# A change to a kernel

A Trainium2 kernel in raw Bass. Each change is traced through the code before it is run; then its result is given, and at the end why.

## The inputs

From the reference program:

~~~python
D_MODEL = 1024
BATCH = 1
SEQ = 256
DEPTH = 1
DEC_BATCH = 8
DEC_SEQ = 4
PAST_LEN = 256
PAGE_SIZE = 128
HEAD_DIM = 64
MIX_WIDTH = D_MODEL
SB_WIDTH = MIX_WIDTH // 2
NSA_WIDTH = MIX_WIDTH - SB_WIDTH
H_SB = SB_WIDTH // HEAD_DIM
H_NSA = NSA_WIDTH // HEAD_DIM
KV_GROUPS = 2
HPG = H_NSA // KV_GROUPS
COMP_BLOCK = 32
COMP_STRIDE = 16
COMP_HID = 128
SEL_BLOCK = 64
TOP_N = 8
WINDOW = 512
Q_BLOCK = 128
PEER_HEADS = 8
N_KEYS = 128
N_EXPERTS = N_KEYS * N_KEYS
PEER_TOPK = 16
D_KEY = 256
TOK_CHUNK = 256
ALPHA = (2.0 * DEPTH) ** 0.25
BETA = (8.0 * DEPTH) ** -0.25
LN_EPS = 1e-5
NEG = -1e30
FORCE = 1e4
SCALE = HEAD_DIM ** -0.5
OFF_SBKV = SB_WIDTH
OFF_QB = 3 * SB_WIDTH
OFF_NSAKV = OFF_QB + NSA_WIDTH
OFF_WIN = OFF_NSAKV + 4 * KV_GROUPS * HEAD_DIM
OFF_GATE = OFF_WIN + 2 * KV_GROUPS * HEAD_DIM
IN_COLS = OFF_GATE + 3 * H_NSA
kernel_name = 'hybrid_stickbreak_nsa_peer_step'
_drawn_inputs = setup_inputs
def setup_inputs(seed: int = 0) -> dict:
    key = jax.random.key(seed)
    ks = jax.random.split(key, 20)
    nrm = lambda k, shape, scale: jax.random.normal(k, shape, jnp.float32) * scale
    n_pages = PAST_LEN // PAGE_SIZE
    n_used = DEC_BATCH * n_pages
    n_pool = n_used + max(1, n_used // 4)
    win_buf = min(WINDOW, PAST_LEN)
    page_table = jax.random.permutation(ks[0], n_pool)[:n_used].reshape(DEC_BATCH, n_pages).astype(jnp.int32)
    return {
        'x_prompt': nrm(ks[1], (BATCH, SEQ, D_MODEL), 1.0),
        'x_sample': nrm(ks[2], (DEC_BATCH, DEC_SEQ, D_MODEL), 1.0),
        'cache_sb_kv': nrm(ks[3], (DEPTH, n_pool, PAGE_SIZE, 2, H_SB, HEAD_DIM), 1.0),
        'cache_nsa_kv': nrm(ks[4], (DEPTH, n_pool, PAGE_SIZE, 4, KV_GROUPS, HEAD_DIM), 1.0),
        'cache_win_kv': nrm(ks[5], (DEPTH, DEC_BATCH, win_buf, 2, KV_GROUPS, HEAD_DIM), 1.0),
        'page_table': page_table,
        'w_in': nrm(ks[6], (DEPTH, D_MODEL, IN_COLS), D_MODEL ** -0.5),
        'cmp_pe': nrm(ks[7], (DEPTH, 2, COMP_BLOCK, HEAD_DIM), 0.1),
        'cmp_w1': nrm(ks[8], (DEPTH, 2, COMP_BLOCK, HEAD_DIM, COMP_HID), (COMP_BLOCK * HEAD_DIM) ** -0.5),
        'cmp_w2': nrm(ks[9], (DEPTH, 2, COMP_HID, HEAD_DIM), COMP_HID ** -0.5),
        'mix_norm_g': 1.0 + nrm(ks[10], (DEPTH, MIX_WIDTH), 0.02),
        'w_out': nrm(ks[11], (DEPTH, MIX_WIDTH, D_MODEL), BETA * MIX_WIDTH ** -0.5),
        'ln1_g': 1.0 + nrm(ks[12], (DEPTH, D_MODEL), 0.02),
        'ln1_b': nrm(ks[13], (DEPTH, D_MODEL), 0.02),
        'peer_w_q': nrm(ks[14], (DEPTH, D_MODEL, PEER_HEADS * D_KEY), D_MODEL ** -0.5),
        'peer_sub_keys': nrm(ks[15], (DEPTH, PEER_HEADS, 2, N_KEYS, D_KEY // 2), (D_KEY // 2) ** -0.5),
        'peer_u': nrm(ks[16], (DEPTH, N_EXPERTS, D_MODEL), D_MODEL ** -0.5),
        'peer_v': nrm(ks[17], (DEPTH, N_EXPERTS, D_MODEL), BETA),
        'ln2_g': 1.0 + nrm(ks[18], (DEPTH, D_MODEL), 0.02),
        'ln2_b': nrm(ks[19], (DEPTH, D_MODEL), 0.02),
    }
def setup_inputs(seed=0):
    import zlib
    import numpy as np
    out = dict(_drawn_inputs(seed))
    spreads = {}
    factors = {}
    for name, (base, spread) in spreads.items():
        noise = np.random.default_rng([zlib.crc32(name.encode()), seed]).standard_normal(out[name].shape)
        drawn = base * np.exp(spread * noise) if base else spread * noise
        out[name] = __import__('jax').numpy.asarray(drawn.astype(out[name].dtype))
    for name, factor in factors.items():
        out[name] = (out[name] * factor).astype(out[name].dtype)
    return out
~~~

## The kernel

This version passes the check below. Parts that the changes do not touch are left out, as marked.

~~~python
from contextlib import ExitStack
import numpy as np
import concourse.bass as bass
from concourse import mybir
F32 = mybir.dt.float32
F32R = mybir.dt.float32r
BF16 = mybir.dt.bfloat16
I32 = mybir.dt.int32
U32 = mybir.dt.uint32
ALU = mybir.AluOpType
ACT = mybir.ActivationFunctionType
AX = mybir.AxisListType.X
D = 1024
KD = D // 128
# ... lines 15 to 17 left out
T = TP + NB * TS
TOK = [(0, 128), (128, 128), (256, 32)]
PAST = 256
# ... lines 21 to 29 left out
KA, VA, QB, CK, SK, SV, WK, WV, GT = 4, 8, 12, 16, 18, 19, 20, 21, 22
# ... lines 31 to 37 left out
def constants():
# ... lines 39 to 43 left out
    c["negones"] = -np.ones((128, 128))
    c["ones"] = np.ones((128, 128))
# ... lines 46 to 63 left out
    tab = np.zeros((128, 2, PAST + 32))
    slope = np.array(SLOPES)[rh][:, None]
    for w in range(2):
        b = w * 4 + R // 32
        tab[:, w, :PAST] = -slope * (PAST + rt[:, None] - np.arange(PAST)[None, :])
        nb, nt = np.arange(32) // 4, np.arange(32) % 4
        ok = (nb[None, :] == b[:, None]) & (nt[None, :] <= rt[:, None])
        tab[:, w, PAST:] = np.where(ok, -slope * (rt[:, None] - nt[None, :]), -BIG)
    c["stab"] = tab.reshape(128, -1)
    c["sctab"] = -slope * (PAST + rt[:, None] - cpos[None, :])
# ... lines 74 to 89 left out
    last = ["ident", "ones", "iota", "rowoff", "rowlen"]
# ... lines 91 to 97 left out
NLIVE = sum(CONST[n][1] for n in ("ident", "ones", "iota", "rowoff", "rowlen"))
def trunk(nc, xT, w_in, w_gate, w_out, w_q, keysT, uT, v, w1, pe_cmp, w2, vecs, cache_sb, cache_nsa,
# ... lines 100 to 102 left out
    with ctx:
# ... lines 104 to 118 left out
        vec = at("vec", [128, 5, KD], bump(5 * KD))
# ... lines 120 to 137 left out
        sqb = kvs[:, 0:KD, 512:512 + T]
# ... lines 139 to 143 left out
        o_hi = at("o_hi", [128, KD, T], o, F32R)
        o_lo = at("o_lo", [128, KD, T], o + KD * T, F32R)
# ... lines 146 to 148 left out
        spb = at("spb", [128, 2, 2, PAST + 32], o + VA * T)
        srow = at("srow", [128, T], o)
        rrow = at("rrow", [128, T], o + T)
        o += ZT * T
        oT = at("oT", [128, KD, T], o)
# ... lines 154 to 230 left out
        ps = ctx.enter_context(nc.psum_tensor("ps", [128, 8, 512], F32))
        def k(name, rows=128):
            a, n = CONST[name]
            return con[0:rows, a:a + n]
        def sem(name):
            return ctx.enter_context(nc.semaphore(name))
        con_in, small_in, pt_in, cmp_in, nsk_in, win_in, keys_in = map(
            sem, ("con_in", "small_in", "pt_in", "cmp_in", "nsk_in", "win_in", "keys_in"))
        x_in = [sem(f"x_in{q}") for q in range(4)]
        kv_in = [sem(f"kv_in{q}") for q in range(4)]
        x_h, x_l, o_h, o_l = map(sem, ("x_h", "x_l", "o_h", "o_l"))
        full = [sem(f"ring_full{r}") for r in range(4)]
        gate_mm, z_sb, v_mm, v_sb, gate_sb, q_ready, cmp_ready, zero_done = map(sem, (
            "gate_mm", "z_sb", "v_mm", "v_sb", "gate_sb", "q_ready", "cmp_ready", "zero_done"))
        pe_zero, ch_mm, ch_sb, ckv_mm, ckv_sb = map(sem, ("pe_zero", "ch_mm", "ch_sb", "ckv_mm", "ckv_sb"))
        sb_qk, sb_zc, sb_ln, sb_sp, sb_tri, sb_arg, sb_w, sb_pv, sb_o = map(sem, (
            "sb_qk", "sb_zc", "sb_ln", "sb_sp", "sb_tri", "sb_arg", "sb_w", "sb_pv", "sb_o"))
        ss_half, ss_qk, ss_ln, ss_sp, ss_tri, ss_arg, ss_w, ss_pv, ss_o = map(sem, (
            "ss_half", "ss_qk", "ss_ln", "ss_sp", "ss_tri", "ss_arg", "ss_w", "ss_pv", "ss_o"))
# ... lines 250 to 257 stand in the diff
            "ln_mm", "ln_c", "ln_sq", "ln_v", "ln_sd", "ln_g", "ln_h"))
        h_h, h_l, q_sb, s_mm, s_sb = map(sem, ("h_h", "h_l", "q_sb", "s_mm", "s_sb"))
        part_hi, w_mm = map(sem, ("part_hi", "w_mm"))
        part_lo = [sem(f"part_lo{r}") for r in range(4)]
        rt_exp_in, rt_exp, rt_pick, rt_t, rt_slot = map(sem, ("rt_exp_in", "rt_exp", "rt_pick", "rt_t", "rt_slot"))
        u_act, one_ready, g_mm, g_sb = map(sem, ("u_act", "one_ready", "g_mm", "g_sb"))
        spill = [sem(f"spill{r}") for r in range(2)]
        a_full = [sem(f"a_full{r}") for r in range(4)]
        y_mul, y_h, y_l, h_sum = map(sem, ("y_mul", "y_h", "y_l", "h_sum"))
        dve_link, act_link = map(sem, ("dve_link", "act_link"))
        out_y, out_kv, out_win = map(sem, ("out_y", "out_kv", "out_win"))
        N_IN, N_OUT, N_Q = GT, KD, 16
        AT_OUT, AT_Q = N_IN, N_IN + N_OUT
# ... lines 271 to 275 left out
        def place(n):
            return n % 4 if n < AT_U + U_ALONE else 4 + n % 2
        block = ctx.enter_context(nc.Block())
        @block.sync
        def _(sp):
            def load(n, src):
                if n >= 4:
                    sp.wait_ge(part_lo[n % 4], 2 * (n // 4))
                sp.dma_start(ring[:, n % 4, :], src).then_inc(full[n % 4], 16)
            load(0, w_in[0])
            for q in range(4):
# ... lines 287 to 293 stand in the diff
                load(AT_OUT + n, w_out[n])
            for n in range(N_Q):
                load(AT_Q + n, w_q[n])
            tile = lambda t, i, r: t[bass.ds(4 * i + r, 1)].rearrange("a p c -> (a p) c")
            def store(r, act_done, dst):
                sp.wait_ge(u_act, act_done)
                sp.dma_start(dst, u_out[:, r % 2, :]).then_inc(spill[r % 2], 16)
            for n in range(8):
                load(AT_U + n, uT[n])
# ... lines 303 to 327 left out
            for c in range(0, KD, 2):
                sp.wait_ge(ln_h, c + 2)
                sp.dma_start(y_out[:, c:c + 2, :], sqb[:, c:c + 2, :]).then_inc(out_y, 16)
# ... lines 331 to 334 left out
        def _(pool):
# ... lines 336 to 342 left out
            pool.dma_start(vec[:, :, :], vecs).then_inc(small_in, 16)
# ... lines 344 to 358 left out
            pool.dma_start(win_out[:, 0:PAST - TS, :], win_rows[:, TS:PAST, :]).then_inc(out_win, 16)
            pool.wait_ge(z_sb, 4 + ZT)
# ... lines 361 to 363 left out
            pool.dma_start(win_out[:, PAST - TS:PAST, 0:128], knat[:, :]).then_inc(out_win, 16)
            pool.dma_start(win_out[:, PAST - TS:PAST, 128:256], vnat[0:32, 2, 5, :]).then_inc(out_win, 16)
# ... lines 366 to 370 left out
        def _(pe):
            mm = nc.tensor.matmul
            ident = k("ident")
            pe.sem_inc(g_mm, 2)
# ... lines 375 to 380 left out
            def project(slot, x, bank, lows, between=lambda kd: None, kds=range(KD), x_low=None):
                for kd in kds:
                    if x_low is not None:
                        pe.wait_ge(x_low, kd + 1)
                    if kd % 4 == 0:
                        pe.wait_ge(lows[0], lows[1 + kd // 4])
                    ins = parts(slot, x[0][:, kd, :], x[1][:, kd, :], kd, bank, kd == 0, kd == KD - 1)
                    if kd % 4 == 3:
                        ins.then_inc(w_mm, 1)
                    between(kd)
            def halves(i, n):
                return part_lo[n % 4], 2 * i + (2 * (n // 4) + 1), 2 * i + (2 * (n // 4) + 2)
            x_parts, o_parts, h_parts = (x_hi, x_lo), (o_hi, o_lo), (h_hi, h_lo)
            with pe.Fori(0, 5) as i:
                for r in range(4):
                    pe.wait_ge(z_sb, 4 * i + r + 1)
                    project(r, x_parts, r, halves(i, r), x_low=None if r else x_l)
            for c in range(20, N_IN):
                pe.wait_ge(z_sb, c + 1)
                project(c % 4, x_parts, c % 4, halves(0, c))
            pe.wait_ge(small_in, 16 * 4)
            pe.wait_ge(z_sb, GT + 1)
# ... lines 403 to 406 left out
            pe.wait_ge(z_sb, 4 + ZT)
# ... lines 408 to 500 left out
            def ns_scores(br, keys_of):
                for b in range(NB):
                    rows = slice(b % 4 * 32, b % 4 * 32 + 32)
                    out = ps[rows, NS[br][b // 4], 0:PAST]
                    mm(out, qbd_b[:, b, :], keys_of(b), start=True, stop=True)
                for w in range(2):
                    ins = mm(ps[:, NS[br][w], PAST:PAST + 32], qbd_b[:, 4 * w:4 * w + 4, :],
# ... lines 508 to 527 left out
            ns_scores(1, lambda b: winkv[:, b, 0:PAST]).then_inc(ns_qk, 1)
# ... lines 529 to 536 left out
            def np_scores(n):
# ... lines 538 to 541 left out
                elif n == 0:
                    pe.wait_ge(ns_s, 1)
# ... lines 544 to 572 left out
                ins.then_inc(np_pv, 1)
            def ss_values(n):
                hp = n // 2
                if n % 2 == 0:
                    mm(ps[:, 7, hp * 64:(hp + 1) * 64], vnat[0:32, 2, hp, :], wb[0:32, 512 + hp * 64:576 + hp * 64],
                       start=True, stop=False)
                for b in range(n % 2 * 4, n % 2 * 4 + 4):
                    for p in range(2):
                        c = hp * 64 + b * 8
                        ins = mm(ps[:, 7, c:c + 8], kvs[:, 2 * b + p, 512 + hp * 128:640 + hp * 128],
# ... lines 583 to 598 stand in the diff
            pe.wait_ge(np_s, 8)
            for w in range(2):
                for br in range(2):
                    for p in range(2):
                        nc.tensor.transpose(ps[:, 2 + br, p * 256 + w * 128:p * 256 + (w + 1) * 128],
                                            spb[:, br, w, p * 128:(p + 1) * 128], ident)
                    nc.tensor.transpose(ps[0:32, 0, br * 256 + w * 128:br * 256 + (w + 1) * 128],
# ... lines 606 to 611 stand in the diff
                for br in range(2):
                    mm(ps[:, 4 + w, 0:128], ptns[:, br, w * 128:(w + 1) * 128], vnat[0:32, 2, 4 + br, :],
                       start=br == 0, stop=False)
                for b in range(4 * w, 4 * w + 4):
                    out = ps[b % 4 * 32:b % 4 * 32 + 32, 4 + w, 0:128]
                    for p in range(2):
                        c = slice(p * 256 + b * 32, p * 256 + (b + 1) * 32)
                        mm(out, ptss[:, 0, c], nsk[:, 2 * b + p, 128:256], start=False, stop=False)
# ... lines 620 to 639 stand in the diff
            def norm_sums(n, x):
                for c in range(KD):
                    pe.wait_ge(m_pre, KD * n + c + 1)
                    ins = mm(ps[:, 0, 0:T], k("ones"), x[:, c, :], start=c == 0, stop=c == KD - 1)
                ins.then_inc(ln_mm, 1)
                for c in range(KD):
                    pe.wait_ge(ln_sq, KD * n + c + 1)
                    ins = mm(ps[:, 1, 0:T], k("ones"), sqb[:, c, :], start=c == 0, stop=c == KD - 1)
                ins.then_inc(ln_v, 1)
            norm_sums(0, xTs)
# ... lines 650 to 656 left out
            for c in range(2):
                project((AT_Q + c) % 4, h_parts, c, halves(0, AT_Q + c), x_low=h_l)
            pe.wait_ge(keys_in, 16)
            with pe.Fori(0, 3) as i:
                for r in range(4):
                    scores(r, keys[:, bass.ds(4 * i + r, 1), :], 4 * i + (4 + r + 1), 4 * i + r + 1)
                    pe.wait_ge(q_sb, 4 * i + r + 3)
                    project((AT_Q + r + 2) % 4, h_parts, (r + 2) % 4, halves(i, AT_Q + r + 2))
            for c in (12, 13):
                scores(c % 4, keys[:, c, :], 4 + c + 1, c + 1)
                project((AT_Q + c + 2) % 4, h_parts, (c + 2) % 4, halves(0, AT_Q + c + 2))
            for r in range(4):
# ... lines 669 to 672 left out
                project((AT_U + r) % 4, h_parts, r, halves(0, AT_U + r))
            def experts_up(first, last):
                with pe.Fori(first, last) as i:
                    for r in range(4):
                        pe.wait_ge(u_act, 4 * i + r + 1)
                        project((AT_U + r) % 4, h_parts, r, halves(i, AT_U + r))
# ... lines 679 to 687 left out
            with pe.Fori(0, T // 32) as i:
                for r in range(4):
# ... lines 690 to 702 left out
                    project(4 + r % 2, h_parts, r, halves(i, AT_U + U_ALONE + r), pair)
# ... lines 704 to 713 left out
            for r in range(4):
                experts_down(r, halves(0, AT_V + r), r + 1, r == 0, False)
            with pe.Fori(1, NE // 4 - 1) as i:
                for r in range(4):
                    experts_down(r, halves(i, AT_V + r), 4 * i + r + 1, False, False)
            for r in range(4):
                experts_down(r, halves(0, AT_V + NE - 4 + r), NE - 3 + r, False, r == 3)
            norm_sums(1, yT)
        @block.scalar
        def _(act):
            A = nc.scalar.activation
            done = [0]
            def link(ins):
                done[0] += 1
                ins.then_inc(act_link, 1)
                act.wait_ge(act_link, done[0])
            def high(ring_slot, arrived, slot, half=None, used=None):
                act.wait_ge(full[ring_slot], arrived)
                if used is not None:
                    act.wait_ge(w_mm, used)
                x = slice(0, D) if half is None else slice(half * D // 2, (half + 1) * D // 2)
# ... lines 735 to 747 stand in the diff
                    nc.scalar.copy(zT[:, bass.ds(4 * i + r, 1), :], ps[:, r:r + 1, 0:T]).then_inc(z_sb, 1)
                    high(r, 16 * i + 32, r)
            for c in range(16, N_IN):
                act.wait_ge(w_mm, 2 * (c + 1))
                nc.scalar.copy(zT[:, c, :], ps[:, c % 4, 0:T]).then_inc(z_sb, 1)
                if c + 4 < N_IN:
                    high_of(c + 4)
            act.wait_ge(gate_mm, 1)
            nc.scalar.copy(zT[0:24, GT, :], ps[0:24, 2, 0:T]).then_inc(z_sb, 1)
            for tt, (t0, n) in enumerate(TOK):
                a, b = (4, 6, 0)[tt], (5, 7, 1)[tt]
                act.wait_ge(v_mm, tt + 1)
                nc.scalar.copy(vnat[0:n, tt, 0:4, :], ps[0:n, a, :].rearrange("p (a b) -> p a b", b=128))
                nc.scalar.copy(vnat[0:n, tt, 4:6, :], ps[0:n, b, 0:256].rearrange("p (a b) -> p a b", b=128))
                if tt == 2:
                    nc.scalar.copy(knat[:, :], ps[0:n, b, 256:384])
                A(gnat[0:n, tt, :], ps[0:n, b, 384:408], ACT.Exp, scale=-1.0).then_inc(v_sb, 1)
            def sb_soft(h):
# ... lines 766 to 769 left out
                nc.scalar.copy(zb[:, x], ps[:, 1 + h % 2, 0:384])
                ins = A(lb[:, x], ps[:, 1 + h % 2, 0:384], ACT.Abs)
                ins.then_inc(sb_zc, 1)
                act.wait_ge(sb_zc, h + 1)
                link(A(lb[:, x], lb[:, x], ACT.Exp, scale=-1.0))
                A(lb[:, x], lb[:, x], ACT.Ln, bias=1.0).then_inc(sb_ln, 1)
            def sb_exp(h):
# ... lines 777 to 780 left out
                A(wb[:, x], ab[:, x], ACT.Exp).then_inc(sb_w, 1)
            def hidden(j):
                act.wait_ge(ch_mm, j + 1)
                link(nc.scalar.copy(cb[:, j:j + 1], ps[:, 5 + j, 2 * NSEQ * NC_:2 * NSEQ * NC_ + 1]))
                A(hdn[:, j, :], ps[:, 5 + j, 0:2 * NSEQ * NC_], ACT.Gelu_apprx_tanh,
# ... lines 786 to 791 left out
            nc.scalar.copy(ckT[:, :, :], ps[:, 7, 0:NSEQ * NC_].rearrange("p (s n) -> p s n", n=NC_)).then_inc(ckv_sb, 1)
            act.wait_ge(ckv_mm, 2)
            for m in range(3):
                w = min(4, NSEQ - 4 * m)
                ins = nc.scalar.copy(cv[:, 4 * m:4 * m + w, :],
# ... lines 797 to 806 left out
            for rows, c, b in parts:
                w = c.stop - c.start
                nc.scalar.copy(zb[rows, c], ps[rows, b, 0:w])
                link(A(lb[rows, c], ps[rows, b, 0:w], ACT.Abs))
            for rows, c, b in parts:
                link(A(lb[rows, c], lb[rows, c], ACT.Exp, scale=-1.0))
            for rows, c, b in parts:
                ins = A(lb[rows, c], lb[rows, c], ACT.Ln, bias=1.0)
            ins.then_inc(ss_ln, 1)
            act.wait_ge(nc_s, 1)
            A(sc_[:, :, :], sc_[:, :, :], ACT.Exp).then_inc(nc_e, 1)
            act.wait_ge(ss_arg, 1)
            act.wait_ge(sb_pv, 8)
            for rows, c, b in parts:
                ins = A(wb[rows, c], ab[rows, c], ACT.Exp)
            ins.then_inc(ss_w, 1)
            act.wait_ge(nc_t, 1)
            for m in range(4):
                ins = nc.scalar.copy(ptc[:, 2 * m:2 * m + 2, :], ps[0:NC_, 3 + m, :].rearrange("p (h t) -> p h t", t=256))
            ins.then_inc(nc_pt, 1)
            def np_exp(n):
                act.wait_ge(np_s, n + 1)
                x = (n % 2) * 16
                for br in range(2):
                    for tt, c in enumerate((slice(0, 128), slice(128, 384))):
                        y = x + 2 * br + tt
                        ins = A(pb[:, n % 2, br, c], pb[:, n % 2, br, c], ACT.Exp, bias=sm[:, y:y + 1],
# ... lines 834 to 836 left out
            for n in range(8):
                if n + 1 < 8:
                    np_exp(n + 1)
                if n == 1:
                    act.wait_ge(ns_s, 1)
                    for w in range(2):
                        for br in range(2):
                            y = 64 + 2 * br + w
                            A(spb[:, br, w, :], spb[:, br, w, :], ACT.Exp, bias=sm[:, y:y + 1], accum_out=sm[:, y + 8:y + 9])
                        y = 64 + 4 + w
                        ins = A(ssc[:, w, :], ssc[:, w, :], ACT.Exp, bias=sm[:, y:y + 1], accum_out=sm[:, y + 8:y + 9])
                    ins.then_inc(ns_e, 1)
                act.wait_ge(np_t, n + 1)
# ... lines 850 to 875 stand in the diff
                act.wait_ge(rm_on, c + 1)
                nc.scalar.copy(o_hi[:, c, :], oT[:, c, :]).then_inc(o_h, 1)
            for n in range(AT_OUT, AT_Q):
                high_of(n + 4, 2 * AT_OUT + 4 + n - AT_OUT + 1 if n < AT_OUT + 4 else 2 * (n + 1))
            def norm_act(n, x, b, out, done):
                for c in range(KD):
                    act.wait_ge(ln_c, KD * n + c + 1)
                    A(sqb[:, c, :], x[:, c, :], ACT.Square).then_inc(ln_sq, 1)
                act.wait_ge(ln_sd, 2 * n + 1)
                A(srow[:, :], srow[:, :], ACT.Sqrt).then_inc(ln_sd, 1)
                for c in range(KD):
                    act.wait_ge(ln_g, KD * n + c + 1)
                    A(out[:, c, :], x[:, c, :], ACT.Identity, bias=vec[:, b, c:c + 1]).then_inc(done, 1)
# ... lines 889 to 891 left out
            act.sem_inc(q_sb, 4)
            act.sem_inc(s_sb, 4)
            def scores_out(c):
                act.wait_ge(s_mm, c + 1)
                nc.scalar.copy(sT[:, 0:2, c, :], ps[:, 4 + c % 4, 0:256].rearrange("p (t k) -> p t k", k=128))
                nc.scalar.copy(sT[0:32, 2, c, :], ps[0:32, 4 + c % 4, 256:384]).then_inc(s_sb, 1)
            for m in range(N_Q):
# ... lines 899 to 901 left out
                nc.scalar.copy(qT[:, m % 4, :], ps[:, m % 4, 0:T]).then_inc(q_sb, 1)
                high_of(AT_Q + m + 4)
                if m >= 2:
                    scores_out(m - 2)
            act.sem_inc(u_act, 4)
            act.sem_inc(g_sb, 4)
            def gelu(i, r, first=0):
# ... lines 909 to 911 left out
                A(u_out[:, r % 2, :], ps[:, r, 0:T], ACT.Gelu_apprx_tanh).then_inc(u_act, 1)
            def gelu_then_high(i, r, first=0):
# ... lines 914 to 916 left out
                high(slot, 16 * i + value, place(n))
# ... lines 918 to 925 left out
            for tt, (t0, n) in enumerate(TOK):
                A(pick[0:n, tt, 2, :], pick[0:n, tt, 2, :], ACT.Exp).then_inc(rt_exp, 1)
            for r in range(8):
                if r == 4:
                    for c in range(3):
                        act.wait_ge(rt_t, c + 1)
                        nc.scalar.copy(slotT[:, c, :], ps[:, 4 + c, 0:T]).then_inc(rt_slot, 1)
# ... lines 933 to 936 left out
            with act.Fori(0, T // 32) as i:
                for r in range(4):
                    slot, value = filled(AT_U + U_ALONE + r + 2)
                    for half in range(2):
# ... lines 941 to 944 left out
                        nc.scalar.copy(gates[:, :, bass.ds(32 * i + (8 * r + 4 * half), 4)],
                                       ps[:, 4 + (2 * r + half) % 4, :].rearrange("p (t j) -> p j t", j=128)
                                       ).then_inc(g_sb, 1)
            def high_y(r, ready, used=None):
# ... lines 949 to 951 left out
                nc.scalar.copy(y_hi[:, r % 2, :], a_in[:, r % 4, :]).then_inc(y_h, 1)
# ... lines 953 to 966 left out
            norm_act(1, yT, 4, sqb, ln_h)
        @block.vector
        def _(dve):
            V = nc.vector
            done = [0]
            def link(ins):
                done[0] += 1
                ins.then_inc(dve_link, 1)
                dve.wait_ge(dve_link, done[0])
            def low(highs, ring_slot, slot, half=None):
                dve.wait_ge(part_hi, highs)
                x = slice(0, D) if half is None else slice(half * D // 2, (half + 1) * D // 2)
                V.tensor_tensor(w_lo[slot][:, x], ring[:, ring_slot, x], w_hi[slot][:, x].bitcast(F32),
                                ALU.subtract).then_inc(part_lo[ring_slot], 2 if half is None else 1)
            lows, routed = [0], []
            def low_next():
                n = lows[0]
                if n == AT_U + U_ALONE - 4 and not routed:
                    return
                low(2 * (n + 1), n % 4, place(n))
                lows[0] = n + 1
            low_next()
            for c in range(KD):
                dve.wait_ge(x_h, c + 1)
                V.tensor_tensor(x_lo[:, c, :], xTs[:, c, :], x_hi[:, c, :].bitcast(F32), ALU.subtract).then_inc(x_l, 1)
            while lows[0] < N_IN:
                low_next()
            dve.wait_ge(z_sb, 4 + ZT)
            link(V.tensor_scalar(zT[:, 0:4, :], zT[:, 0:4, :], SCALE, None, ALU.mult))
            link(V.tensor_scalar(zT[:, QB:QB + 4, :], zT[:, QB:QB + 4, :], SCALE, None, ALU.mult))
# ... lines 997 to 1011 left out
            for rows, tt in ((slice(0, 128), slice(0, 2)), (slice(0, 32), slice(2, 3))):
                link(V.tensor_scalar(gnat[rows, tt, :], gnat[rows, tt, :], 1.0, None, ALU.add))
                link(V.reciprocal(gnat[rows, tt, :], gnat[rows, tt, :]))
            def sb_plus(h):
# ... lines 1016 to 1019 left out
                link(V.scalar_tensor_tensor(sp_[:, x:x + 384], zb[:, x:x + 384], 0.0, lb[:, x:x + 384],
                                            ALU.max, ALU.add))
                V.tensor_tensor(sp_[:, x:x + 128], sp_[:, x:x + 128], k("keep"), ALU.mult)
                V.tensor_tensor(sp_[:, x + 256:x + 384], sp_[:, x + 256:x + 384], k("keep"),
                                ALU.mult).then_inc(sb_sp, 1)
            def sb_out(hp):
                dve.wait_ge(sb_pv, 2 * hp + 2)
                V.tensor_copy(oT[:, hp, 0:256], ps[:, 5 + hp % 2, 0:256]).then_inc(sb_o, 1)
            sb_plus(0)
            for h in range(8):
# ... lines 1030 to 1035 left out
                V.tensor_tensor(ab[:, x:x + 384], zb[:, x:x + 384], ps[:, 3 + h % 2, 0:384],
                                ALU.add).then_inc(sb_arg, 1)
# ... lines 1038 to 1042 left out
            V.scalar_tensor_tensor(sp_[:, 0:512], zb[:, 0:512], 0.0, lb[:, 0:512], ALU.max, ALU.add)
            link(V.scalar_tensor_tensor(sp_[0:32, 512:768], zb[0:32, 512:768], 0.0, lb[0:32, 512:768],
                                        ALU.max, ALU.add))
            V.tensor_tensor(sp_[0:32, 512:768], sp_[0:32, 512:768], k("keepn", 32), ALU.mult).then_inc(ss_sp, 1)
            dve.wait_ge(nc_qk, 1)
            for g in range(2):
                ins = V.tensor_tensor(sc_[:, 8 * g:8 * g + 8, :],
                                      ps[:, 5 + g, 0:128].rearrange("p (a b) -> p a b", b=16)[:, :, 0:NC_],
                                      k("cbias").rearrange("p (a b) -> p a b", b=NC_)[:, 8 * g:8 * g + 8, :], ALU.add)
# ... lines 1052 to 1055 left out
            V.tensor_tensor(sc_[:, :, :], sc_[:, :, :], wide(mx), ALU.subtract).then_inc(nc_s, 1)
            dve.wait_ge(ss_tri, 1)
            dve.wait_ge(sb_w, 8)
            V.tensor_tensor(ab[:, 0:512], zb[:, 0:512], ps[:, 3, 0:512], ALU.add)
            V.tensor_tensor(ab[0:32, 512:768], zb[0:32, 512:768], ps[0:32, 4, 0:256], ALU.add).then_inc(ss_arg, 1)
# ... lines 1061 to 1063 left out
            link(V.tensor_tensor(v4, v4, cm, ALU.mult))
            link(V.tensor_reduce(tot, sc_[:, :, :], AX, ALU.add))
            link(V.tensor_scalar(tot, tot, 1.0, None, ALU.max))
            link(V.reciprocal(tot, tot))
            gate = gnat[:, 0:2, :].rearrange("p w (h b) -> p h w b", b=3)
            link(V.tensor_tensor(mx.rearrange("p (h w) -> p h w", w=2), tot.rearrange("p (h w) -> p h w", w=2),
                                 gate[:, :, :, 0], ALU.mult))
            V.tensor_tensor(sc_[:, :, :], sc_[:, :, :], wide(mx), ALU.mult).then_inc(nc_p, 1)
            dve.wait_ge(ns_qk, 1)
            dve.wait_ge(out_kv, 32)
# ... lines 1074 to 1080 stand in the diff
            link(V.tensor_tensor(g3, ps[:, 1, 320:368].rearrange("p (w h b) -> p w h b", h=8, b=3),
                                 k("rowhead").unsqueeze(1).unsqueeze(3).to_broadcast([128, 2, 8, 3]), ALU.mult))
            V.tensor_reduce(sm[:, 64:68].rearrange("p (b w) -> p b w", w=2), spb[:, :, :, :], AX, ALU.max, negate=True)
            V.tensor_reduce(grow[:, :, :], gtmp[:, :, :].rearrange("p w (h b) -> p w b h", b=3), AX, ALU.add)
            link(V.tensor_reduce(sm[:, 68:70], ssc[:, :, :], AX, ALU.max, negate=True))
            V.tensor_copy(sm[:, 88:90], sm[:, 68:70]).then_inc(ns_s, 1)
            HEADS = [(n // 2, n % 2) for n in range(8)]
            def np_bias(n):
                r, g = HEADS[n]
                dve.wait_ge(np_qk, n + 1)
# ... lines 1091 to 1096 left out
                link(V.scalar_tensor_tensor(pb[:, n % 2, :, :], k("dist").unsqueeze(1).to_broadcast([128, 2, 384]),
                                            SLOPES[g * 4 + r], ps[:, b:b + 2, 0:384], ALU.mult, ALU.add))
# ... lines 1099 to 1101 left out
            def np_scale(n):
# ... lines 1103 to 1106 left out
                link(V.reciprocal(sm[:, x + 4:x + 8], sm[:, x + 4:x + 8]))
                link(V.tensor_tensor(sm[:, x + 8:x + 12].rearrange("p (b w) -> p b w", w=2),
                                     sm[:, x + 4:x + 8].rearrange("p (b w) -> p b w", w=2),
                                     gnat[:, 0:2, 3 * h + 1:3 * h + 3].rearrange("p w b -> p b w"), ALU.mult))
                for br in range(2):
                    for tt, c in enumerate((slice(0, 128), slice(128, 384))):
                        y = x + 8 + 2 * br + tt
                        ins = V.tensor_scalar(pb[:, n % 2, br, c], pb[:, n % 2, br, c], sm[:, y:y + 1], None, ALU.mult)
                ins.then_inc(np_p, 1)
            def np_out(r):
                dve.wait_ge(np_pv, 2 * r + 2)
                V.tensor_copy(oT[:, 4 + r, 0:256], ps[:, 6, 0:256]).then_inc(np_o, 1)
            def ns_scale():
                dve.wait_ge(ns_e, 1)
                link(V.reciprocal(sm[:, 72:78], sm[:, 72:78]))
                V.tensor_tensor(sm[:, 80:84].rearrange("p (b w) -> p b w", w=2),
                                sm[:, 72:76].rearrange("p (b w) -> p b w", w=2),
                                grow[:, :, 1:3].rearrange("p w b -> p b w"), ALU.mult)
                link(V.tensor_tensor(sm[:, 84:86], sm[:, 76:78], grow[:, :, 0], ALU.mult))
                for w in range(2):
                    for br in range(2):
                        y = 80 + 2 * br + w
                        V.tensor_scalar(spb[:, br, w, :], spb[:, br, w, :], sm[:, y:y + 1], None, ALU.mult)
                    ins = V.tensor_scalar(ssc[:, w, :], ssc[:, w, :], sm[:, 84 + w:85 + w], None, ALU.mult)
                ins.then_inc(ns_p, 1)
# ... lines 1132 to 1134 left out
                    np_bias(n + 1)
                np_scale(n)
                if n == 1:
                    ns_scale()
                if n in (3, 5, 7):
                    np_out((n - 3) // 2)
            np_out(3)
            dve.wait_ge(ss_pv, 1)
            for g in range(2):
                half = slice(g * HD, (g + 1) * HD)
# ... lines 1145 to 1181 stand in the diff
                for c in range(KD):
                    V.tensor_tensor(x[:, c, :], x[:, c, :], srow[:, :], ALU.subtract).then_inc(ln_c, 1)
                dve.wait_ge(ln_v, n + 1)
                V.tensor_scalar(srow[:, :], ps[:, 1, 0:T], 1.0 / D, EPS, ALU.mult, ALU.add).then_inc(ln_sd, 1)
                dve.wait_ge(ln_sd, 2 * n + 2)
                link(V.reciprocal(rrow[:, :], srow[:, :]))
                for c in range(KD):
                    V.scalar_tensor_tensor(x[:, c, :], x[:, c, :], vec[:, g, c:c + 1], rrow[:, :],
                                           ALU.mult, ALU.mult).then_inc(ln_g, 1)
                    after(c)
            for c in range(KD):
                dve.wait_ge(w_mm, 2 * AT_OUT + (4 + c + 1 if c < 4 else 2 * (c + 1)))
                V.scalar_tensor_tensor(xTs[:, c, :], xTs[:, c, :], ALPHA, ps[:, 4 + c % 4, 0:T],
                                       ALU.mult, ALU.add).then_inc(m_pre, 1)
                if c < KD - 1:
                    low_next()
            def h_low(c):
                dve.wait_ge(h_h, c + 1)
                V.scalar_tensor_tensor(h_lo[:, c, :], xTs[:, c, :], vec[:, 2, c:c + 1], h_hi[:, c, :].bitcast(F32),
                                       ALU.add, ALU.subtract).then_inc(h_l, 1)
# ... lines 1202 to 1204 left out
            while lows[0] < AT_Q + 4:
                low_next()
            owed = [1.0]
            def pace(work, per_tile=PACE):
                owed[0] += work / per_tile
                while owed[0] >= 1:
                    low_next()
# ... lines 1212 to 1236 left out
            for tt, (t0, n) in enumerate(TOK):
# ... lines 1238 to 1240 left out
                for i in range(5):
                    w = ROWLEN[i]
                    V.tensor_tensor(cand[R, :, ROWOFF[i]:ROWOFF[i] + w], s2[:, :, 0:w],
                                    s1[:, :, i:i + 1].to_broadcast([n, 8, w]), ALU.add)
                V.tensor_tensor(cand[R, :, ROWOFF[5]:ROWOFF[8]].rearrange("p h (i j) -> p h i j", j=2),
                                s1[:, :, 5:8].unsqueeze(3).to_broadcast([n, 8, 3, 2]),
                                s2[:, :, 0:2].unsqueeze(2).to_broadcast([n, 8, 3, 2]), ALU.add)
                link(V.tensor_tensor(cand[R, :, ROWOFF[8]:NCAND], s1[:, :, 8:16],
                                     s2[:, :, 0:1].to_broadcast([n, 8, 8]), ALU.add))
# ... lines 1250 to 1252 left out
                V.tensor_tensor(pick[R, tt, 2, :].rearrange("p (h k) -> p h k", k=TOPK), topv[R, :, :],
                                topv[R, :, 0:1].to_broadcast([n, 8, TOPK]), ALU.subtract).then_inc(rt_exp_in, 1)
                link(V.tensor_copy(posf[R, :], pos[R, :, :].rearrange("p h k -> p (h k)")))
                V.tensor_copy(dlt[R, :, :, 0:1], idf[R, :, :, 0:1])
                link(V.tensor_tensor(dlt[R, :, :, 1:TOPK], idf[R, :, :, 1:TOPK], idf[R, :, :, 0:TOPK - 1], ALU.subtract))
# ... lines 1258 to 1261 left out
                def pick_from(out, steps):
                    link(V.tensor_tensor(prod[R, :, :].rearrange("p (h k) i -> p h k i", k=TOPK),
                                         step[R, :, :].rearrange("p (h k) i -> p h k i", k=TOPK), steps, ALU.mult))
                    pace(1)
                    link(V.tensor_reduce(out, prod[R, :, :], AX, ALU.add))
# ... lines 1267 to 1270 left out
                link(V.tensor_tensor(posf[R, :], posf[R, :], rowo[R, :], ALU.subtract))
# ... lines 1272 to 1275 left out
            while lows[0] < AT_U + U_ALONE - 4:
                low_next()
            routed.append(True)
            for tt, (t0, n) in enumerate(TOK):
# ... lines 1280 to 1282 left out
                link(V.tensor_reduce(ssum[R, tt, :], e, AX, ALU.add))
                link(V.reciprocal(ssum[R, tt, :], ssum[R, tt, :]))
                V.tensor_tensor(e, e, ssum[R, tt, :].unsqueeze(2).to_broadcast([n, 8, TOPK]), ALU.mult).then_inc(rt_pick, 1)
            while lows[0] < AT_U + U_ALONE:
                low_next()
# ... lines 1288 to 1294 left out
            with dve.Fori(0, T // 32) as i:
                for r in range(4):
                    for q in range(4):
                        t0 = 8 * r + 2 * q
                        dve.wait_ge(g_mm, 16 * i + (4 * r + q + 1))
                        for t in range(2):
                            at_t = bass.ds(32 * i + (t0 + t), 1)
                            V.tensor_scalar(one_a[:, q % 2, t, :], k("iota"), slotT[:, 0, at_t], slotT[:, 2, at_t],
                                            ALU.is_equal, ALU.mult)
# ... lines 1304 to 1310 left out
            def weigh(r, j, arrived):
                dve.wait_ge(a_full[r], arrived)
                V.tensor_tensor(a_in[:, r, :].unsqueeze(1), a_in[:, r, :].unsqueeze(1), gates[:, j, :],
                                ALU.mult).then_inc(y_mul, 1)
            def low_y(r, ready):
                dve.wait_ge(y_h, ready)
                V.tensor_tensor(y_lo[:, r % 2, :], a_in[:, r % 4, :], y_hi[:, r % 2, :].bitcast(F32),
                                ALU.subtract).then_inc(y_l, 1)
# ... lines 1319 to 1336 left out
            for r in range(4):
                lows_down(0, NE - 4 + r, r < 3)
                c = slice(2 * r, 2 * r + 2)
                V.tensor_tensor(yT[:, c, :], h_hi[:, c, :].bitcast(F32), h_lo[:, c, :].bitcast(F32), ALU.add
                                ).then_inc(h_sum, 1)
            dve.wait_ge(h_sum, 4)
            for c in range(KD):
                dve.wait_ge(w_mm, 2 * (AT_V + NE) - 1 + c // 4)
                V.scalar_tensor_tensor(yT[:, c, :], yT[:, c, :], ALPHA, ps[:, c, 0:T],
                                       ALU.mult, ALU.add).then_inc(m_pre, 1)
            norm(1, yT, 3)
def lay_out(x_prompt, x_sample, cache_sb_kv, cache_nsa_kv, cache_win_kv, page_table, w_in, cmp_pe, cmp_w1,
# ... lines 1349 to 1353 left out
    def tiles(w):
# ... lines 1355 to 1372 left out
    win = np_(cache_win_kv)[0].reshape(NB, PAST, 2, 128)
    win_kT = win[:, :, 0].transpose(2, 0, 1)
    win_v = win[:, :, 1].reshape(NB, 2, 128, 128).transpose(2, 0, 1, 3).reshape(128, NB, 256)
    return {
        "xT": f(feat(x)), "w_in": f(tiles(w[:, :GT * 128])),
        "w_gate": f(w[:, GT * 128:].reshape(KD, 128, 24).transpose(1, 0, 2)),
        "w_out": f(tiles(wo)), "w_q": f(tiles(np_(peer_w_q)[0])),
# ... lines 1380 to 1387 left out
        "win_rows": f(win.reshape(NB, PAST, 256)), "page_table": f(np_(page_table).reshape(1, PAGES)),
        "consts": CONST_ARRAY,
    }
OUTPUTS = [((128, KD, T), "float32"), ((128, 14, T), "float32"), ((NB, PAST, 256), "float32")]
def take_out(y, kv, win):
# ... lines 1393 to 1396 left out
    return (c(y[:TP].reshape(1, TP, D)), c(y[TP:].reshape(NB, TS, D)),
# ... lines 1398 to 1400 left out
            c(win.reshape(1, NB, PAST, 2, 2, HD)))
# ... lines 1402 to 1413 left out
~~~

## The check

Each version is built for the chip and then run in the instruction-level simulator with its race detector on. The run must end, and the outputs must be finite and agree with the reference within bounds. A version can fail by a data race, a semaphore race, a deadlock, NaN or inf, wrong values, a read of memory that it has not written, or a refusal by the build. The simulator fills memory that was never written with NaN and refuses most reads of bytes that still belong to an earlier tile.

## Change 1, to the kernel above

~~~diff
--- before.py
+++ after.py
@@ -250,8 +250,8 @@
         nc_qk, nc_s, nc_e, nc_p, nc_t, nc_pt = map(sem, ("nc_qk", "nc_s", "nc_e", "nc_p", "nc_t", "nc_pt"))
         np_qk, np_s, np_e, np_p, np_t, np_pt, np_pv, np_o = map(sem, (
             "np_qk", "np_s", "np_e", "np_p", "np_t", "np_pt", "np_pv", "np_o"))
-        ns_qk, ns_r, ns_t, ns_s, ns_e, ns_p, ns_tb, ns_pt, ns_pv, ns_o = map(sem, (
-            "ns_qk", "ns_r", "ns_t", "ns_s", "ns_e", "ns_p", "ns_tb", "ns_pt", "ns_pv", "ns_o"))
+        ns_qk, ns_b, ns_r, ns_t, ns_s, ns_e, ns_p, ns_tb, ns_pt, ns_pv, ns_o = map(sem, (
+            "ns_qk", "ns_b", "ns_r", "ns_t", "ns_s", "ns_e", "ns_p", "ns_tb", "ns_pt", "ns_pv", "ns_o"))
         rm_sq, rm_mm, rm_sd, rm_on = map(sem, ("rm_sq", "rm_mm", "rm_sd", "rm_on"))
         m_pre = sem("m_pre")
         ln_mm, ln_c, ln_sq, ln_v, ln_sd, ln_g, ln_h = map(sem, (
@@ -287,7 +287,7 @@
                 sp.dma_start(xTs[:, 2 * q:2 * q + 2, :], xT[:, 2 * q:2 * q + 2, :]).then_inc(x_in[q], 16)
             for n in range(1, N_IN):
                 load(n, w_in[n])
-                if n == 8:
+                if n == 6:
                     sp.dma_start(con[:, :], consts).then_inc(con_in, 16)
             sp.wait_ge(ss_w, 1)
             for n in range(N_OUT):
@@ -583,16 +583,19 @@
                                  wb[:, p * 256 + c:p * 256 + c + 8], start=False, stop=(b == NB - 1 and p == 1))
                 if n == 7:
                     ins.then_inc(ss_pv, 1)
+            pe.wait_ge(ss_w, 1)
+            pe.wait_ge(ns_b, 1)
+            ss_values(0)
             np_scores(0)
             np_scores(1)
-            pe.wait_ge(ss_w, 1)
+            ss_values(1)
             for n in range(9):
                 if n < 8:
                     np_turn(n)
                 if n + 2 < 8:
                     np_scores(n + 2)
-                if n < 8:
-                    ss_values(n)
+                if n + 2 < 8:
+                    ss_values(n + 2)
                 if n >= 1:
                     np_values(n - 1)
             pe.wait_ge(ns_p, 1)
@@ -606,6 +609,12 @@
                                         spb[:, br, w, 256:288], ident)
                 ins = nc.tensor.transpose(ps[0:NC_, 1, w * 128:(w + 1) * 128], ssc[:, w, :], ident)
             ins.then_inc(ns_tb, 1)
+            def rms_sums(m):
+                for j in range(4):
+                    pe.wait_ge(rm_sq, 4 * m + j + 1)
+                    ins = mm(ps[:, (7, 3)[m], 0:T], k("ones"), sqb[:, 4 * m + j, :], start=j == 0, stop=j == 3)
+                ins.then_inc(rm_mm, 1)
+            rms_sums(0)
             pe.wait_ge(ns_pt, 1)
             pe.wait_ge(np_pt, 8)
             for w in range(2):
@@ -620,20 +629,18 @@
                         mm(out, ptss[:, 1, c], winkv[:, b, 256 + p * 128:384 + p * 128], start=False, stop=False)
                     ins = mm(out, ptcs[:, b * 32:(b + 1) * 32], cv[:, 1 + b, :], start=False, stop=True)
             ins.then_inc(ns_pv, 1)
-            def rms_sums(m):
-                for j in range(4):
-                    pe.wait_ge(rm_sq, 4 * m + j + 1)
-                    ins = mm(ps[:, (7, 3)[m], 0:T], k("ones"), sqb[:, 4 * m + j, :], start=j == 0, stop=j == 3)
-                ins.then_inc(rm_mm, 1)
-            rms_sums(0)
             pe.wait_ge(ns_r, 1)
             for w in range(2):
                 ins = nc.tensor.transpose(ps[:, 6, w * 128:(w + 1) * 128], os_[:, w, :], ident)
             ins.then_inc(ns_t, 1)
+            def first_tiles(tiles, kds):
+                for c in tiles:
+                    project(place(AT_OUT + c), o_parts, 4 + c, halves(0, AT_OUT + c), kds=kds, x_low=o_l)
+            first_tiles((0, 1), range(4))
             rms_sums(1)
-            for kds in (range(4), range(4, KD)):
-                for c in range(4):
-                    project(place(AT_OUT + c), o_parts, 4 + c, halves(0, AT_OUT + c), kds=kds, x_low=o_l)
+            pe.wait_ge(ns_o, 1)
+            first_tiles((2, 3), range(4))
+            first_tiles(range(4), range(4, KD))
             for c in range(4, KD):
                 pe.wait_ge(m_pre, c - 3)
                 project(place(AT_OUT + c), o_parts, c, halves(0, AT_OUT + c))
@@ -735,13 +742,13 @@
                 nc.scalar.copy(w_hi[slot][:, x], ring[:, ring_slot, x]).then_inc(part_hi, 2 if half is None else 1)
             def high_of(n, used=None):
                 high(*filled(n), place(n), used=used)
+            act.sem_inc(z_sb, 4)
             high_of(0)
             for c in range(KD):
                 act.wait_ge(x_in[c // 2], 16)
                 nc.scalar.copy(x_hi[:, c, :], xTs[:, c, :]).then_inc(x_h, 1)
             for n in range(1, 4):
                 high_of(n)
-            act.sem_inc(z_sb, 4)
             with act.Fori(0, 4) as i:
                 for r in range(4):
                     act.wait_ge(w_mm, 8 * i + 2 * (r + 1))
@@ -850,26 +857,28 @@
                 if n >= 2:
                     act.wait_ge(np_pv, n - 1)
                 nc.scalar.copy(ptb[:, n % 2, :, :], ps[:, 4:6, 0:384]).then_inc(np_pt, 1)
+            act.wait_ge(ss_o, 1)
+            for c in range(4):
+                A(sqb[:, c, :], oT[:, c, :], ACT.Square).then_inc(rm_sq, 1)
             act.wait_ge(ns_tb, 1)
             nc.scalar.copy(ptss[:, :, :], ps[:, 2:4, :])
             nc.scalar.copy(ptns[:, :, :], ps[0:32, 0, :].rearrange("p (a b) -> p a b", b=256))
             nc.scalar.copy(ptcs[:, :], ps[0:NC_, 1, 0:256]).then_inc(ns_pt, 1)
-            act.wait_ge(ss_o, 1)
+            act.wait_ge(rm_sd, 1)
+            A(srow[:, :], srow[:, :], ACT.Sqrt).then_inc(rm_sd, 1)
+            for n in range(AT_OUT, AT_OUT + 2):
+                high_of(n)
             for c in range(4):
-                A(sqb[:, c, :], oT[:, c, :], ACT.Square).then_inc(rm_sq, 1)
-            for n in range(AT_OUT, AT_OUT + 4):
+                act.wait_ge(rm_on, c + 1)
+                nc.scalar.copy(o_hi[:, c, :], oT[:, c, :]).then_inc(o_h, 1)
+            for n in range(AT_OUT + 2, AT_OUT + 4):
                 high_of(n)
             act.wait_ge(ns_pv, 1)
             nc.scalar.copy(os_[:, :, :], ps[:, 4:6, 0:128]).then_inc(ns_r, 1)
-            act.wait_ge(rm_sd, 1)
-            A(srow[:, :], srow[:, :], ACT.Sqrt).then_inc(rm_sd, 1)
             act.wait_ge(ns_o, 1)
             act.wait_ge(np_o, 4)
             for c in range(4, KD):
                 A(sqb[:, c, :], oT[:, c, :], ACT.Square).then_inc(rm_sq, 1)
-            for c in range(4):
-                act.wait_ge(rm_on, c + 1)
-                nc.scalar.copy(o_hi[:, c, :], oT[:, c, :]).then_inc(o_h, 1)
             act.wait_ge(rm_sd, 3)
             A(rrow[:, :], rrow[:, :], ACT.Sqrt).then_inc(rm_sd, 1)
             for c in range(4, KD):
@@ -1074,7 +1083,8 @@
             tab = k("stab").rearrange("p (w s) -> p w s", w=2)
             V.tensor_tensor(spb[:, 0, :, :], ps[:, 1:3, 0:PAST + 32], tab, ALU.add)
             for w in range(2):
-                V.tensor_tensor(spb[:, 1, w, :], ps[:, (0, 7)[w], 0:PAST + 32], tab[:, w, :], ALU.add)
+                ins = V.tensor_tensor(spb[:, 1, w, :], ps[:, (0, 7)[w], 0:PAST + 32], tab[:, w, :], ALU.add)
+            ins.then_inc(ns_b, 1)
             V.tensor_tensor(ssc[:, :, :], ps[:, 1, 288:320].rearrange("p (w n) -> p w n", n=16)[:, :, 0:NC_],
                             k("sctab").unsqueeze(1).to_broadcast([128, 2, NC_]), ALU.add)
             g3 = gtmp[:, :, :].rearrange("p w (h b) -> p w h b", b=3)
@@ -1145,37 +1155,41 @@
                 ins = V.tensor_copy(oT[half, 0:4, TP:T].rearrange("p h (b t) -> p h b t", t=TS),
                                     ps[half, 7, 0:256].rearrange("p (h b g t) -> p h b g t", h=4, b=NB, g=2)[:, :, :, g, :])
             ins.then_inc(ss_o, 1)
-            for q in range(4):
-                low_next()
+            def scaled(c):
+                V.scalar_tensor_tensor(oT[:, c, :], oT[:, c, :], vec[:, 0, c:c + 1], (srow, rrow)[c // 4][:, :],
+                                       ALU.mult, ALU.mult).then_inc(rm_on, 1)
+            def o_low(c):
+                dve.wait_ge(o_h, c + 1)
+                V.tensor_tensor(o_lo[:, c, :], oT[:, c, :], o_hi[:, c, :].bitcast(F32), ALU.subtract).then_inc(o_l, 1)
             dve.wait_ge(small_in, 16 * 4)
             dve.wait_ge(rm_mm, 1)
             V.tensor_scalar(srow[:, :], ps[:, 7, 0:T], 1.0 / 512, EPS, ALU.mult, ALU.add).then_inc(rm_sd, 1)
+            dve.wait_ge(rm_sd, 2)
+            link(V.reciprocal(srow[:, :], srow[:, :]))
+            for c in range(4):
+                scaled(c)
+            low_next()
+            low_next()
+            for c in range(4):
+                o_low(c)
+            low_next()
+            low_next()
             dve.wait_ge(ns_t, 1)
             for g in range(2):
                 half = slice(g * HD, (g + 1) * HD)
                 ins = V.tensor_copy(oT[half, 4:8, TP:T].rearrange("p r (b t) -> p b r t", t=TS),
                                     ps[half, 6, 0:256].rearrange("p (b g r t) -> p b g r t", g=2, r=4, t=TS)[:, :, g, :, :])
             ins.then_inc(ns_o, 1)
-            def scaled(c):
-                V.scalar_tensor_tensor(oT[:, c, :], oT[:, c, :], vec[:, 0, c:c + 1], (srow, rrow)[c // 4][:, :],
-                                       ALU.mult, ALU.mult).then_inc(rm_on, 1)
-            def o_low(c):
-                dve.wait_ge(o_h, c + 1)
-                V.tensor_tensor(o_lo[:, c, :], oT[:, c, :], o_hi[:, c, :].bitcast(F32), ALU.subtract).then_inc(o_l, 1)
-            dve.wait_ge(rm_sd, 2)
-            link(V.reciprocal(srow[:, :], srow[:, :]))
-            for c in range(4):
-                scaled(c)
             dve.wait_ge(rm_mm, 2)
             V.tensor_scalar(rrow[:, :], ps[:, 3, 0:T], 1.0 / 512, EPS, ALU.mult, ALU.add).then_inc(rm_sd, 1)
-            for c in range(3):
-                o_low(c)
             dve.wait_ge(rm_sd, 4)
             link(V.reciprocal(rrow[:, :], rrow[:, :]))
             for c in range(4, KD):
                 scaled(c)
-            for c in range(3, KD):
-                o_low(c)
+                if c >= 6:
+                    o_low(c - 2)
+            o_low(6)
+            o_low(7)
             def norm(n, x, g, after=lambda c: None):
                 dve.wait_ge(ln_mm, n + 1)
                 link(V.tensor_scalar(srow[:, :], ps[:, 0, 0:T], 1.0 / D, None, ALU.mult))
~~~

### Trace

1. Hunks in order.
 - Semaphore `ns_b` is added.
 - The `consts` load into `con` moves from after tile 8 to after tile 6.
 - PE: `ss_values` (bank 7) runs two turns earlier, behind `ss_w` and `ns_b`.
 - PE: `rms_sums(0)` (bank 7, `sqb`) moves ahead of the `ns_pt` wait. The first output projection is split into `first_tiles` over banks 4 to 7, with a wait on `ns_o`.
 - ACT: `sem_inc(z_sb, 4)` goes first. Squares 0..3 precede `ns_tb`. The `srow` sqrt and the `o_hi` copies 0..3 precede `ns_pv`.
 - DVE: the second `spb` add increments `ns_b`. `scaled(0..3)` and `o_low(0..3)` precede `ns_t`. The tail interleaves `scaled` with `o_low`.

2. `ns_b` is one more name in both the tuple and the string, eleven against eleven, in the same order, so every name keeps its own semaphore. It has one producer, `ins.then_inc(ns_b, 1)`, and one waiter.

3. `con` load. At n=6, `load(6)` waits for `part_lo[2] >= 2`, given by the low part of tile 2; the constants then follow. Tile 2 needs no constants: it needs `high_of(2)` and `low_next`. Consumers of `con` still come behind the wait on `con_in`, whose increment stays 16. What occupied those bytes before is in left-out lines; no printed instruction writes there before the load.

4. Early `z_sb`. Can PE now read unfinished operands? PE waits `z_sb >= 1`, then for tile 0 `x_l >= kd+1` and `part_lo[0] >= 1` at kd 0, `>= 2` at kd 4. DVE raises `x_l` only after `x_h >= c+1`, and `part_lo[0]` only after `part_hi >= 2`. Both halves of each operand are therefore complete. Tile 1 waits `part_lo[1]` in the same way, and by then `x_l` has reached 8. ACT is the only printed producer of `z_sb`. Its first copy, to `zT[:,0]` from bank 0, waits `w_mm >= 2`, so the early 4 is only bank credit. `part_hi` is not affected.

5. `ss_values` schedule. Calls are 0, then 1 after `np_scores(1)`, then n+2 for n=0..5, which gives 2..7. Each runs once and in order. `start=True` comes at n=0,2,4,6, each on a fresh 64-column range. The Trainium skill's PSUM page says a start clears the whole bank's bits, not its data. The earlier range is finished by then: call 1 ends range 0 before call 2 opens range 1. Nothing later accumulates on a cleared range. On the chip the stop flag has no effect there.

6. Does `ss_values(0)` hit a live bank 7? Bank 7 holds the window scores, read by `spb[:, 1, w, :]` at w=1. That very instruction carries `ns_b`, and PE waits on it. The following DVE reads are in bank 1 only (`ps[:, 1, 288:320]`, `ps[:, 1, 320:368]`), and `np_scores(0)` still contains the `ns_s` wait. The printed np consumers use banks 4:6 for turns, bank 6 for output and `b:b+2` for scores; the definition of b is left out, and it is unchanged. `wb` is complete by `ss_w`, waited before call 0. `kvs` arrival waits are in left-out lines; `ss_values` itself prints none.

7. Could these waits deadlock? `ss_w` comes after `ss_arg` and `sb_pv >= 8` on ACT, before its `nc_t` wait. `ns_b` needs `ns_qk`, which PE issued earlier, and `out_kv` 32, which pool issues independently of `ss_values`. `ss_pv` now arrives earlier; DVE still reaches it after `np_out(3)`, which needs `np_pv >= 8` and thus `np_values(7)` at loop n=8. PE has that without DVE's `ss_o`.

8. First rms sum. Squares 0..3 overwrite `kvs[:, 0:4, 512:800]`. ACT first waits `ss_o`, which follows `ss_pv`, so the last `kvs` value read is over. `oT[0:4]` is complete too: `ss_o` sits on the last of those ordered DVE writes. `rms_sums(0)` opens bank 7 only after `rm_sq >= 1`, hence after `ss_o`, the end of DVE's bank-7 reads. PE issues `ns_tb` before waiting on `rm_sq`, and ACT makes the squares before waiting on `ns_tb`, so neither blocks the other.

9. The next chain. PE raises `rm_mm` 1, DVE writes `srow` and raises `rm_sd` to 1, ACT takes the sqrt and raises it to 2, DVE takes the reciprocal through `link`, then scales and raises `rm_on` 1..4. ACT does highs 22 and 23, copies `o_hi` 0..3, then does highs 24 and 25. DVE does lows 22 and 23, `o_low` 0..3, lows 24 and 25. The orders match with no backward wait. `load(22)` needs `part_lo[2] >= 10`, reached with tiles 2,6,10,14,18; `load(25)` needs `part_lo[1] >= 12`, reached with 1,5,...,21. PE's `ns_pv` depends on `ns_pt`, `np_pt` and, through `rms_sums(0)`, `rm_sq`, which ACT has issued. ACT then reaches `ns_pv` and raises `ns_r`.

10. Are `rm_sd` counts ambiguous? The producers alternate: DVE 1, ACT 2, DVE 3, ACT 4. DVE's 3 comes after its own wait for 2, and ACT's 4 after its wait for 3. No other increment can meet a wait.

11. Projection banks. Tiles 0 and 1 write banks 4 and 5. ACT's `os_` copy read them and raised `ns_r`, on which PE waited before the transposes. `halves(0,22)` is (`part_lo[2]`, 11, 12), and low 22 brings the count to 12; tile 23 is alike on `part_lo[3]`. `o_l >= 1..4` comes before DVE's `ns_t` wait, so no cycle arises. Tile 2 writes bank 6 behind `ns_o`, raised on the last DVE read. Tile 3 writes bank 7, whose `srow` read precedes `rm_sd` 1 and hence the awaited `o_l`. `rms_sums(1)` uses bank 3, whose ACT read ended with `ns_pt`; its start does not touch the open groups in 4 and 5.

12. `w_mm` counts. The first halves of tiles 0,1,2,3 give 44+4, the second halves give 44+4+c+1. DVE waits `2*AT_OUT + 4 + c + 1`, so the totals agree. High 26 waits for the same totals, so slot reuse is unharmed.

13. Tail. `scaled` 4,5,6, `o_low(4)`, `scaled(7)`, `o_low(5)`, 6, 7. ACT's `o_hi` copy 4 needs `rm_on >= 5`, already issued. Each `o_low` has its `o_h` wait. All eight chunks are covered once, and `o_l` counts in order. The writes to chunks 4..7 of `oT` that the squares read come before `ns_o`, ahead of those squares.

14. Earlier writes and overlays. `srow`, `rrow` and `spb` share an area with `zT`-sized slots. `o_hi` and `o_lo` 0..3 are now written while PE may still read `ptss`, `ptns`, `ptcs`, `nsk`, `winkv`, `cv`, and before `os_` is used. Does `o_hi` alias `srow`, both written `o`? The first kernel copied `o_hi[0]` after `rm_on >= 1` while `scaled(1)` read `srow`, with nothing ordering them. Race-free passing code therefore implies that `o` changes in the omitted lines between. Even if `spb` lay under `o_lo`, its transposes end at `ns_tb`, before `o_low`. The addresses of `ptss`, `ptns`, `ptcs`, `os_` and their neighbours are left out, so this overlap cannot be settled by a printed line.

15. Weighing. Semaphore counts, banks and cross-engine order close on printed lines. The riskiest printed access is `ss_values(0)` on bank 7, closed by `pe.wait_ge(ns_b, 1)`. What stays open is an unseen overlay of `o_hi`/`o_lo` or `srow` with the ns value operands, which would be a data race. With nothing printed that shows one, the forecast is a pass.

Verdict before the run: it passes the check (chance of passing: 73 in 100).

### Result

The version passed the check.

## Why change 1 passed

A near version failed with a data race:

~~~text
PsumBankConflict: PSUM bank conflict (core 0): PE WRITE(ps) and the earlier DVE READ(ps) both use PSUM bank 7, partitions 0-31, and nothing orders them: the earlier instruction is DVE instruction #102 and engine PE is only synchronized with DVE instructions through #99.
Prior Instruction I-4748 : DVE TensorTensor out=[dt.float32@spb_63_set+864:[[1152, 128], [1, 288]]] in=[dt.float32@ps_set+3584:[[4096, 128], [1, 288]], dt.float32@con_49_set+1870:[[2949, 128], [1, 288]]] op=AluOpType.add 
[cut]
~~~

From that version to this one:

~~~diff
--- before.py
+++ after.py
@@ -251,6 +251,6 @@
         np_qk, np_s, np_e, np_p, np_t, np_pt, np_pv, np_o = map(sem, (
             "np_qk", "np_s", "np_e", "np_p", "np_t", "np_pt", "np_pv", "np_o"))
-        ns_qk, ns_r, ns_t, ns_s, ns_e, ns_p, ns_tb, ns_pt, ns_pv, ns_o = map(sem, (
-            "ns_qk", "ns_r", "ns_t", "ns_s", "ns_e", "ns_p", "ns_tb", "ns_pt", "ns_pv", "ns_o"))
+        ns_qk, ns_b, ns_r, ns_t, ns_s, ns_e, ns_p, ns_tb, ns_pt, ns_pv, ns_o = map(sem, (
+            "ns_qk", "ns_b", "ns_r", "ns_t", "ns_s", "ns_e", "ns_p", "ns_tb", "ns_pt", "ns_pv", "ns_o"))
         rm_sq, rm_mm, rm_sd, rm_on = map(sem, ("rm_sq", "rm_mm", "rm_sd", "rm_on"))
         m_pre = sem("m_pre")
@@ -585,4 +585,5 @@
                     ins.then_inc(ss_pv, 1)
             pe.wait_ge(ss_w, 1)
+            pe.wait_ge(ns_b, 1)
             ss_values(0)
             np_scores(0)
@@ -1083,5 +1084,6 @@
             V.tensor_tensor(spb[:, 0, :, :], ps[:, 1:3, 0:PAST + 32], tab, ALU.add)
             for w in range(2):
-                V.tensor_tensor(spb[:, 1, w, :], ps[:, (0, 7)[w], 0:PAST + 32], tab[:, w, :], ALU.add)
+                ins = V.tensor_tensor(spb[:, 1, w, :], ps[:, (0, 7)[w], 0:PAST + 32], tab[:, w, :], ALU.add)
+            ins.then_inc(ns_b, 1)
             V.tensor_tensor(ssc[:, :, :], ps[:, 1, 288:320].rearrange("p (w n) -> p w n", n=16)[:, :, 0:NC_],
                             k("sctab").unsqueeze(1).to_broadcast([128, 2, NC_]), ALU.add)
~~~

The riskiest move is `ss_values(0)`, which now runs before `np_scores(0)`. Its first matmul writes `ps[:, 7, ...]` with `start=True`. DVE reads bank 7 in the `spb[:, 1, w, :]` add at w=1, where `(0, 7)[w]` picks 7. In the kernel before the change, `np_scores(0)` with its `pe.wait_ge(ns_s, 1)` came before the first `ss_values`, and `ns_s` is raised after that read.

In this version `pe.wait_ge(ns_b, 1)` stands before `ss_values(0)`, and `ns_b` is raised by the w=1 add itself. The PSUM reads of DVE between that add and the `ns_s` increment are of bank 1 only.

The near version has `ss_values(0)` behind `ss_w` alone. The message names a PE write and DVE instruction #102, I-4748, a TensorTensor from `ps_set+3584`. 3584 is 7 times 512, so this is bank 7, and the output `spb_63_set+864` is 3 times 288, the w=1 slice of branch 1. PE was synchronized only through #99.

The rule, that PE and DVE accesses to one bank and quadrant must be ordered, comes from the message and from the Trainium skill's page on PSUM, which describes a collision as a hardware error with wrong data. The chip case is not run.

The trace in hindsight. The forecast was right. Step 6 decided it: it found the w=1 read of bank 7, the `ns_b` increment on that instruction and the PE wait, which is exactly the pair in the near version's message. Steps 3, 6, 7 and 14 touched left-out lines: the earlier owner of the `con` bytes, the body of `np_scores`, the arrival waits for `kvs`, the DMA that raises `out_kv` (step 7 states as a fact that pool issues it, and no printed line shows this), and the addresses of `ptss`, `ptns`, `ptcs` and `os_` against `o_hi` and `o_lo`. Step 14 also inferred the layout from earlier passing code. The pass settles these doubts for the simulator: no race was reported on the overlays.

To carry over. When a group of matmuls is moved ahead of a call that held a wait, list the last reader of its PSUM bank on every other engine and check that a wait before the new position covers that reader.
